# A change to a kernel

A Trainium2 kernel in raw Bass. Each change is traced through the code before it is run; then its result is given, and at the end why.

## The inputs

From the reference program:

~~~python
D_MODEL = 1024
BATCH = 1
SEQ = 512
DEPTH = 1
N_META = 16
HEAD_DIM = 64
SWA_Q_HEADS = D_MODEL // (2 * HEAD_DIM)
SWA_KV_HEADS = max(SWA_Q_HEADS // 4, 1)
SWA_GROUP = SWA_Q_HEADS // SWA_KV_HEADS
FOX_HEADS = D_MODEL // (2 * HEAD_DIM)
SWA_Q_W = SWA_Q_HEADS * HEAD_DIM
SWA_KV_W = SWA_KV_HEADS * HEAD_DIM
FOX_W = FOX_HEADS * HEAD_DIM
D_MIX = SWA_Q_W + FOX_W
OFF_QA = SWA_Q_W
OFF_KA = OFF_QA + SWA_KV_W
OFF_VA = OFF_KA + SWA_KV_W
OFF_QB = OFF_VA + FOX_W
OFF_KB = OFF_QB + FOX_W
OFF_VB = OFF_KB + FOX_W
D_PROJ = OFF_VB + FOX_HEADS
WINDOW = 128
BLOCK = 128
N_BUCKETS = 32
MAX_DISTANCE = 128
D_FF = -(-8 * D_MODEL // (3 * 256)) * 256
EPS = 1e-6
NEG_INF = -1e30
DEPTH_2 = 2
CONF_WIDTH = 512
CONF_KERNEL = 31
SC_WIDTH = 512
SC_KERNEL = 3
MLA_HEADS = 8
QK_NOPE = 64
QK_ROPE = 32
V_HEAD = 64
Q_LORA = 384
KV_LORA = 256
MLA_WIDTH = MLA_HEADS * V_HEAD
ROPE_THETA = 10000.0
Q_BLOCK = 128
N_BRANCH = 3
LN_EPS = 1e-5
RMS_EPS = 1e-6
ADA_SCALE = 0.5
def setup_inputs(seed=0):
    out = dict(first_inputs(seed))
    for name, value in second_inputs(seed + 1).items():
        if name != "x":
            out[name + "_2"] = value
    return out
def setup_inputs(seed=0):
    import zlib
    import numpy as np
    out = dict(_drawn_inputs(seed))
    spreads = {}
    factors = {'sinks': 8.0,
     'b_ada_2': 4.742,
     'conv_a_w_2': 3.335,
     'conv_a_b_2': 8.0,
     'ln_a_g_2': 8.0,
     'ln_a_b_2': 8.0,
     'w_a_out_2': 3.112,
     'q_norm_g_2': 8.0,
     'kv_norm_g_2': 8.0,
     'w_uq_2': 8.0,
     'w_ukv_2': 5.327,
     'w_c_out_2': 5.282}
    for name, (base, spread) in spreads.items():
        noise = np.random.default_rng([zlib.crc32(name.encode()), seed]).standard_normal(out[name].shape)
        drawn = base * np.exp(spread * noise) if base else spread * noise
        out[name] = __import__('jax').numpy.asarray(drawn.astype(out[name].dtype))
    for name, factor in factors.items():
        out[name] = (out[name] * factor).astype(out[name].dtype)
    return out
~~~

## The kernel

This version passes the check below. Parts that the changes do not touch are left out, as marked.

~~~python
import math
from contextlib import ExitStack
import numpy as np
import concourse.bass as bass
from concourse import mybir
ALU = mybir.AluOpType
ACT = mybir.ActivationFunctionType
AX = mybir.AxisListType
F32 = mybir.dt.float32
F32R = mybir.dt.float32r
I32 = mybir.dt.int32
P = 128
T = 512
NM = 16
D = 1024
KD = D // P
DH = 64
HEADS = 8
FF = 2816
KF = FF // P
NB = T // P
LAYERS = 2
# ... lines 23 to 26 left out
MLA_SCALE = (64 + 32) ** -0.5
# ... lines 28 to 31 left out
SLOT = 2048
NBUF = 3
# ... lines 34 to 38 left out
N_SLOTS = SLOTS1 + LAYERS * SLOTS2
ROW_W, ROW_M = 384, 272
ROW = ROW_W + ROW_M
V_BADA, V_CAW = 0, 24
V_CAB = V_CAW + KC * TAPS
V_LAG, V_LAB = V_CAB + KC, V_CAB + 2 * KC
# ... lines 45 to 54 left out
    def add(self, k=1):
        self.n += k
# ... lines 57 to 64 left out
class Chain:
    def __init__(self, eng, sem, base=0):
        self.eng, self.sem, self.base, self.n = eng, sem, base, 0
# ... lines 68 to 73 left out
    def link(self, ins):
        self.need(self.mark(ins))
TF1, TF2 = 3 + NB + 1 + 3 + 6 + 6 + KF + 2 * KD - 1, 68
FILL1 = (5 + 3 + 4 + 4 + KF + 1, 4 + 3 + 4 + 4 + KF + 1)
# ... lines 78 to 84 stand in the diff
HC = T // 2
SUM_ORDER = (0, 1, 2, 5, 3, 4)
OWN1, OWN2 = 130, 195
BATCHES = 2 * HEADS * 2
FOX_BATCHES = BATCHES // 2
S_Q2, S_QA, S_OF, S_OW = 6, 7, 9, 11
Q2_TILES, QA_TILES, OF_TILES = 2, 4, 8
DENSE_STEPS = KD * (Q2_TILES + QA_TILES) + 4 * OF_TILES
# ... lines 93 to 102 left out
def tiles_ended(j):
    return [dense_step(i)[0] for i in range(dense_until(j - 1), dense_until(j))
            if dense_step(i)[1] == dense_step(i)[2] - 1]
# ... lines 106 to 127 left out
def program(nc, a, out):
    ctx = ExitStack()
    with ctx:
        base = (nc.sbuf_base + 31) // 32 * 32
        at = [base]
        def sb_at(name, shape, dt, offset):
            assert offset + 4 * int(np.prod(shape[1:])) <= nc.sbuf_usable_end // 32 * 32, name
            return nc.alloc_sbuf_tensor_at(name, shape, dt, offset=offset)
        def sb(name, shape, dt=F32, offset=None):
            if offset is not None:
                at[0] = offset
            t = sb_at(name, shape, dt, at[0])
            at[0] += (4 * int(np.prod(shape[1:])) + 31) // 32 * 32
            return t
        def sem(name):
            return ctx.enter_context(nc.semaphore(name))
        h = sb("h", [P, KD, T])
        o_xh = at[0]
        Xh1 = sb("Xh1", [P, KD, NM + T], F32R)
        Xh = sb_at("Xh", [P, KD, T], F32R, o_xh)
        o_xl = at[0]
        Xl1 = sb("Xl1", [P, KD, NM + T], F32R)
        Xf1 = sb_at("Xf1", [P, KD, NM + T], F32, o_xl)
# ... lines 151 to 153 left out
        w_raw = sb("w_raw", [P, NBUF, SLOT])
# ... lines 155 to 157 left out
        ident = sb("ident", [P, P])
        ones = sb("ones", [P, P])
        mask = sb("mask", [P, NM + 384 + P])
        vec1 = sb("vec1", [P, 4 * KD])
        vec2 = sb("vec2", [P, LAYERS, NV2])
        ropec = sb("ropec", [P, 4])
        ada = sb("ada", [P, LAYERS * 24])
        eps = sb("eps", [P, 2])
        pos = sb_at("pos", [P, T], I32, at[0])
        rope_q = sb("rope_q", [P, T])
# ... lines 168 to 174 stand in the diff
        rinv = sb("rinv", [P, 4])
        esink = sb("esink", [P, 4])
# ... lines 177 to 181 left out
        bfb = sb("bfb", [P, 8])
# ... lines 183 to 185 left out
        ntab = sb("ntab", [33, 8])
# ... lines 187 to 191 left out
        Qb = sb("Qb", [P, HEADS, T])
        Qa = sb("Qa", [P, 4, T])
        o_kb = at[0]
        Kb = sb("Kb", [P, HEADS, NM + T])
        o_ka = at[0]
        at[0] += 4 * (NM + T)
        V = sb("V", [P, NB, 640])
        Vm = sb("Vm", [P, 640])
        y1 = sb_at("y1", [P, KD, T], F32, o_qb)
# ... lines 201 to 216 left out
        tabb_hi = sb("tabb_hi", [33, HEADS, P], F32R, offset=o_p)
        o_hot = at[0]
        onehot = sb("onehot", [33, ROW])
        onehot_r = sb_at("onehot_r", [33, ROW], F32R, o_hot)
        tabb_lo = sb("tabb_lo", [33, HEADS, P], F32R)
        assert at[0] <= o_end
        cum_tri = sb("cum_tri", [P, NM + T], offset=o_end)
# ... lines 224 to 230 stand in the diff
        fx = sb("fx", [P, NB + 1, 8])
        fa = sb("fa", [P, NB + 1, 8])
        ls = sb("ls", [P, NB + 1, 8])
        Ka = [sb_at("Ka0", [P, NM + T], F32, o_ka), sb("Ka1", [P, NM + T])]
# ... lines 235 to 262 left out
        va = tmp[:, :, :].rearrange("p a n -> p (a n)")[:, 0:NM + T]
# ... lines 264 to 287 left out
        def bank(b, n=T, p0=0, p1=P, c0=0):
            return ps[p0:p1, b * T + c0:b * T + c0 + n]
        def vec(L, c):
            return vec2[:, bass.ds(L, 1), c]
        B_O, B_ST = 6, 7
        def sum_banks(L, c):
            return (3, 4) if c == 0 else (0, 1) if L + 1 < LAYERS else (2, 5)
        def spread_banks(L, c):
            return (B_O, B_ST) if c == 0 else (0, 1) if L + 1 < LAYERS else (3, 4)
        LAT_BANK = (2, 3, 4, 5, 0, 6)
        VC_BANK = (4, 5, 0, 1)
        consts_in = sem("consts_in")
# ... lines 300 to 305 stand in the diff
        w_landed = [sem(f"w_landed{i}") for i in range(NBUF)]
        w_hi_done = sem("w_hi_done")
        w_lo_done = sem("w_lo_done")
        tile_full = sem("tile_full")
        slot_done = sem("slot_done")
        bank_read = [sem("bank_read0"), sem("bank_read1")]
        sq_ready = sem("sq_ready")
        sq_added = sem("sq_added")
        sum_full = sem("sum_full")
        factor_done = sem("factor_done")
        r_spread = sem("r_spread")
# ... lines 317 to 326 left out
        rt_done = sem("rt_done")
        t_ready = sem("t_ready")
        hi_done = sem("hi_done")
        lo_done = sem("lo_done")
        dve_own = sem("dve_own")
        act_own = sem("act_own")
# ... lines 333 to 340 stand in the diff
        f_biased = sem("f_biased")
        f_log = sem("f_log")
# ... lines 343 to 347 left out
        va_copied = sem("va_copied")
        va_turned = sem("va_turned")
        v_read = sem("v_read")
        rows_out = sem("rows_out")
        pads_zero = sem("pads_zero")
        rows_zero = sem("rows_zero")
        sink_done = sem("sink_done")
        tabb_done = sem("tabb_done")
# ... lines 356 to 402 left out
        scratch = nc.dram_tensor("bias_scratch", (HEADS, P * ROW + ROW), F32, kind="Internal").ap()
        block = ctx.enter_context(nc.Block())
        N_CONST = 6
# ... lines 406 to 415 stand in the diff
            for c in range(2):
                for i in range(4):
                    sp.wait_ge(ln_out, KD * c + 2 * i + 2)
                    sp.dma_start(out[:, 2 * i:2 * i + 2, HC * c:HC * (c + 1)],
                                 h[:, 2 * i:2 * i + 2, HC * c:HC * (c + 1)]).then_inc(out_done, 16)
            sp.wait_ge(out_done, 128)
        @block.gpsimd
        def _(pool):
            pool.dma_start(ident[:, :], a["ident"]).then_inc(first_in, 16)
            pool.dma_start(vec1[:, :], a["vec1"]).then_inc(first_in, 16)
            for i, pad in enumerate((Vm[:, :], PTm[:, :, :], Ka[0][DH:P, :], Ka[1][0:DH, :], Kb[DH:P, :, :])):
# ... lines 427 to 433 stand in the diff
            pool.dma_start(bfb[:, :], a["b_forget"].partition_broadcast(P)).then_inc(consts_in, 16)
            pool.dma_start(sinkb[:, :], a["sinks"].partition_broadcast(P)).then_inc(consts_in, 16)
            pool.dma_start(pos[:, :], a["positions"].partition_broadcast(P)).then_inc(pos_in, 16)
            def add_up(n, norm, tiles):
                if not (isinstance(norm, int) and norm == 0):
                    pool.wait_ge(consts_in, 16 * N_CONST)
                    pool.wait_ge(sum_full, norm)
                (first, s0, c0), (second, s1, c1) = tiles[:2]
                pool.wait_ge(s0, c0)
                pool.wait_ge(s1, c1)
                nc.gpsimd.tensor_tensor(acc[:, :], first, second, ALU.add).then_inc(sq_added, 2)
# ... lines 445 to 450 left out
            for i in range(2):
                heads = slice(HEADS // 2 * i, HEADS // 2 * (i + 1))
# ... lines 453 to 457 left out
            def skew(dst, c0, n):
                src = scratch[:, c0:c0 + P * (ROW - 1)].rearrange("h (p r) -> p h r", r=ROW - 1)[:, :, 0:n]
# ... lines 460 to 502 left out
        def _(pe):
# ... lines 504 to 508 left out
            def mm3(o_, whi, wlo, xhi, xlo, start, stop):
                nc.tensor.matmul(o_, whi, xhi, start=start, stop=False)
                nc.tensor.matmul(o_, whi, xlo, start=False, stop=False)
                return nc.tensor.matmul(o_, wlo, xhi, start=False, stop=stop)
# ... lines 513 to 537 left out
            def token_sums(norm, n_added, late, b):
                pe.wait_ge(sq_added, n_added)
                if norm:
                    pe.wait_ge(rt_done, norm)
                for t in range(NB):
                    last = nc.tensor.matmul(bank(b, 1, c0=t), acc[:, t * P:(t + 1) * P], ones[:, 0:1], start=t == 0,
                                            stop=not late and t == NB - 1)
                for i in late:
                    pe.wait_ge(sq_ready, KD * norm + i + 1)
                    for t in range(NB):
                        last = nc.tensor.matmul(bank(b, 1, c0=t), sq[:, i % 2, t * P:(t + 1) * P], ones[:, 0:1],
                                                start=False, stop=i == KD - 1 and t == NB - 1)
                last.then_inc(sum_full, 1)
            def spread(n, b):
                pe.wait_ge(factor_done, n)
                for t in range(NB):
                    last = nc.tensor.matmul(bank(b, P, c0=P * t), ri[:, t:t + 1].to_broadcast([P, P]), ident[:, :],
                                            start=True, stop=True)
                last.then_inc(r_spread, 1)
            def bias_row(hd):
                if hd:
                    pe.wait_ge(brow_done, hd)
                else:
                    pe.wait_ge(v_read, 1)
                    pe.wait_ge(tabb_done, 1)
                for o_, c in ((bank(4, ROW_W), slice(0, ROW_W)), (bank(5, ROW_M), slice(ROW_W, ROW))):
                    nc.tensor.matmul(o_, tabb_hi[:, hd, :], onehot_r[:, c], start=True, stop=False)
                    last = nc.tensor.matmul(o_, tabb_lo[:, hd, :], onehot_r[:, c], start=False, stop=True)
                last.then_inc(brow_full, 1)
            HALF = (NM + T) // 2
# ... lines 568 to 630 stand in the diff
                    if g == 3 and t % 2 == 0:
                        pe.wait_ge(bank_read[t // 2], fills.f[t // 2].val())
                    for kk in range(4):
                        k = 4 * (g - 3) + kk
                        whi, wlo = w(g, kk * T, T)
                        c = slice(NM + t * P, NM + (t + 1) * P)
                        last = mm3(bank(t), Xh1[:, k, c], Xl1[:, k, c],
                                   whi, wlo, k == 0, k == KD - 1)
                    if g == 4:
                        last.then_inc(tile_full, 1)
# ... lines 641 to 674 left out
            def swa_scores(j):
                i, kv = (j - FOX_BATCHES) // 4, j % 2
# ... lines 677 to 708 left out
            def values(j):
# ... lines 710 to 716 left out
                heads = []
# ... lines 718 to 905 left out
            def half_sum(L, c, i):
# ... lines 907 to 923 left out
                if i in (3, 4):
                    pe.wait_ge(sq_ready, SQ1 + SQUARES2 * (L + 1) - 6 + 2 * c + i)
                    last = block_sums(var_bank, sq[:, i - 3, :], c, False, i == 4)
                    if i == 4:
                        last.then_inc(sum_full, 1)
            def block_spread(b, col, c):
                for t in range(2):
                    last = nc.tensor.matmul(bank(b, P, c0=P * t), col[:, 2 * c + t:2 * c + t + 1].to_broadcast([P, P]),
                                            ident[:, :], start=True, stop=True)
                return last
            def mean_spread(L, c):
# ... lines 935 to 941 stand in the diff
                G = SLOTS1 + SLOTS2 * L
                nsum = NORM1 + NORM2 * L
# ... lines 944 to 1022 left out
                for hd in range(HEADS):
                    for b in range(NB):
                        if hd:
                            pe.wait_ge(pt2_done, U0 + (NB * (hd - 1) + b + 1))
                        rows, keys = slice(b * P, (b + 1) * P), slice(0, P * (b + 1))
# ... lines 1028 to 1119 left out
        def _(sc):
            def act_(o_, i_, f, **kw):
                return nc.scalar.activation(o_, i_, f, **kw)
# ... lines 1123 to 1129 stand in the diff
                last = act_(w_hi[:, g % NBUF, c], w_raw[:, g % NBUF, c], ACT.Copy)
                last.then_inc(w_hi_done, 4 if part is None else 1)
            def square(src, n, k, width=D):
                if not (isinstance(n, int) and n < 2):
                    sc.wait_ge(sq_added, n - 1)
                act_(sq[:, k % 2, :], src, ACT.Square, scale=width ** -0.5).then_inc(sq_ready, 1)
            def root(norm, e=0):
                sc.wait_ge(sum_full, norm + 1)
                act_(R[:, :], bank(B_ST), ACT.Sqrt, bias=eps[:, e:e + 1]).then_inc(rt_done, 1)
            def hi(dst, n, k, src=None):
                sc.wait_ge(t_ready, n + 1)
                act_(dst, tmp[:, k % 2, :] if src is None else src, ACT.Copy).then_inc(hi_done, 1)
            def full(tf, g, last):
                if last:
                    sc.wait_ge(slot_done, g + 1)
                else:
                    tf.add()
# ... lines 1147 to 1153 stand in the diff
            def bias_row(hd):
                sc.wait_ge(brow_full, hd + 1)
                act_(brow[:, hd, 0:ROW_W], bank(4, ROW_W), ACT.Copy)
                act_(brow[:, hd, ROW_W:ROW], bank(5, ROW_M), ACT.Copy).then_inc(brow_done, 1)
            def token_root(norm, b):
                sc.wait_ge(sum_full, norm + 1)
# ... lines 1160 to 1181 stand in the diff
            sc.wait_ge(pads_zero, 5)
            for kv in range(2):
                r = slice(DH * kv, DH * (kv + 1))
# ... lines 1185 to 1242 stand in the diff
                sc.wait_ge(max_done, j + 1)
                if j >= 2:
                    sc.wait_ge(t_full, j - 1)
                if j >= FOX_BATCHES:
                    i = batch_head(j) - HEADS
# ... lines 1248 to 1250 left out
                for i, (_, n, c0, r0) in enumerate(batch_columns(j)):
                    act_(Pr[:, j % 2, r0:r0 + n], ps[:, base + c0:base + c0 + n], ACT.Exp, scale=-1.0,
                         bias=nmax[:, k0 + i:k0 + i + 1], accum_out=rsum[:, k0 + i:k0 + i + 1]).then_inc(exp_done, 1)
            def turned_copy(j):
# ... lines 1255 to 1259 left out
                act_(PT[:, j % 2, 0:n], ps[:, c + 2 * P:c + 2 * P + n], ACT.Copy)
                act_(PTm[0:NM, j % 2, :], ps[0:NM, c:c + 2 * P], ACT.Copy).then_inc(pt_done, 1)
            def out_hi(i):
                sc.wait_ge(pv_done, 2 * (i + 1))
                if i == 4:
# ... lines 1265 to 1279 stand in the diff
            for j in range(BATCHES):
                if j % 2:
# ... lines 1282 to 1294 left out
            for s in range(S_OW, S_GU):
                for j in range(4):
# ... lines 1297 to 1302 left out
                    if n == 6:
                        slot_hi(S_GU + 1)
            token_root(1, B_ST)
            for j in range(KD):
                sc.wait_ge(t_ready, KD + j + 1)
                act_(Xh[:, j, :], h[:, j, :], ACT.Identity, scale=vec1[:, 2 * KD + j:2 * KD + j + 1]
                     ).then_inc(hi_done, 1)
# ... lines 1310 to 1316 stand in the diff
            def down_hi(q):
                if q >= 2:
                    sc.wait_ge(slot_done, q + (S_DOWN - 1))
                for kk in range(2):
                    act_(act_h[:, 2 * (q % 2) + kk, :], act[:, 2 * q + kk, :], ACT.Copy).then_inc(ah_done, 1)
# ... lines 1322 to 1337 left out
            def down_square(j, c):
                cs = slice(HC * c, HC * (c + 1))
                if c == 0:
                    full(tf, SLOTS1 - 1, False)
                    src = bank(j, HC)
                else:
# ... lines 1344 to 1347 left out
                    src = y[:, j, cs]
# ... lines 1349 to 1391 left out
            for L in range(LAYERS):
# ... lines 1393 to 1555 left out
                def half_x(j, c):
# ... lines 1557 to 1561 left out
                    else:
                        sc.wait_ge(x_norm, 2 * KD * (L + 1) + (KD * c + j + 1))
                        for dst in (Xf, Xh):
                            last = act_(dst[:, j, cs], h[:, j, cs], ACT.Identity, scale=lnp[:, 0, j:j + 1],
                                        bias=lnp[:, 1, j:j + 1])
# ... lines 1567 to 1599 left out
        def _(ve):
            own = Chain(ve, dve_own)
            def tt(o_, a_, b_, op):
                return nc.vector.tensor_tensor(o_, a_, b_, op)
            def ts(o_, a_, s1, s2, op0, op1=None):
                return nc.vector.tensor_scalar(o_, a_, s1, s2, op0, op1) if op1 is not None else \
                    nc.vector.tensor_scalar(o_, a_, s1, s2, op0)
            def stt(o_, a_, s_, b_, op0, op1):
                return nc.vector.scalar_tensor_tensor(o_, a_, s_, b_, op0, op1)
            def slot_lo(g, part=None):
                if g >= N_SLOTS:
                    return
                ve.wait_ge(w_hi_done, 4 * g + (4 if part is None else part + 1))
                c = slice(0, SLOT) if part is None else slice(part * SLOT // 4, (part + 1) * SLOT // 4)
                last = tt(w_lo[:, g % NBUF, c], w_raw[:, g % NBUF, c], w_hi[:, g % NBUF, c], ALU.subtract)
                last.then_inc(w_lo_done, 4 if part is None else 1)
            def rest(n, k, xh, xl, src=None):
                ve.wait_ge(hi_done, n + 1)
                tt(xl, tmp[:, k % 2, :] if src is None else src, xh, ALU.subtract).then_inc(lo_done, 1)
# ... lines 1619 to 1635 left out
            def full(tf, g, last):
                if last:
                    ve.wait_ge(slot_done, g + 1)
                else:
                    tf.add()
                    ve.wait_ge(tile_full, tf.val())
            tf = Tally()
            nc.vector.memset(eps[:, 0:1], 1e-6)
            nc.vector.memset(eps[:, 1:2], 1e-5)
            nc.vector.memset(ones[:, :], 1.0).then_inc(init_done, 1)
            nc.vector.memset(fx[:, NB, :], 0.0)
            ve.wait_ge(init_done, 1)
# ... lines 1648 to 1714 stand in the diff
            for part in (TWO_PI_1, TWO_PI_2, TWO_PI_3):
                own.link(stt(ang, cnt, -part, ang, ALU.mult, ALU.add))
            own.link(ts(ang, ang, ropec[:, 2:3], 3.1415925, ALU.add, ALU.min))
            ts(ang, ang, -3.1415925, None, ALU.max).then_inc(ang_done, 1)
            ve.wait_ge(cum_full, 1)
            nc.vector.tensor_copy(cum[:, 0:NM], bank(B_O, NM, 0, 8))
            own.link(nc.vector.tensor_copy(cum[:, NM:NM + T], bank(B_ST, T, 0, 8)))
            ts(ncum[:, 0:NM], cum[:, 0:NM], -1.0, None, ALU.mult).then_inc(cum_done, 1)
            ts(ncum[:, NM:NM + T], cum[:, NM:NM + T], -1.0, None, ALU.mult).then_inc(cum_done, 1)
            ve.wait_ge(rows_zero, 1)
            nc.vector.memset(Qb[64:66, :, :], 1.0).then_inc(rows_out, 1)
# ... lines 1726 to 1737 stand in the diff
                ve.wait_ge(s_full, j + 1)
                for i, (b, n, c0, _) in enumerate(batch_columns(j)):
# ... lines 1740 to 1765 left out
            def out_lo(i):
                ve.wait_ge(o_hi, i + 1)
                tt(ol[i], bank(B_O + i % 2), oh[i], ALU.subtract).then_inc(o_lo, 1)
            maxima(0)
            for j in range(BATCHES):
                normed(j)
                if j + 1 == FOX_BATCHES:
                    ve.wait_ge(bias_in, 64)
# ... lines 1774 to 1779 stand in the diff
                    out_lo(j // 4 - 1)
            out_lo(7)
            def add_y_square(j):
                ve.wait_ge(sq_ready, KD + j + 1)
                if j == 1:
                    ve.wait_ge(sum_full, 1)
                    tt(acc[:, :], sq[:, 0, :], sq[:, 1, :], ALU.add).then_inc(sq_added, 2)
                else:
                    ve.wait_ge(sq_added, KD + j)
                    tt(acc[:, :], acc[:, :], sq[:, j % 2, :], ALU.add).then_inc(sq_added, 1)
# ... lines 1790 to 1803 left out
            def raw_rest(j):
                ve.wait_ge(hi_done, KD + j + 1)
                stt(Xl[:, j, :], h[:, j, :], vec1[:, 2 * KD + j:2 * KD + j + 1], Xh[:, j, :], ALU.mult, ALU.subtract
                    ).then_inc(lo_done, 1)
            def add_square(j):
                ve.wait_ge(sq_ready, 2 * KD + j + 1)
                if j == 1:
                    tt(acc[:, :], sq[:, 0, :], sq[:, 1, :], ALU.add).then_inc(sq_added, 2)
                elif j > 1:
                    ve.wait_ge(sq_added, 2 * KD + j)
# ... lines 1814 to 1820 stand in the diff
                if j:
                    raw_rest(j - 1)
# ... lines 1823 to 1899 left out
            def down_roots(c):
                two = slice(2 * c, 2 * c + 2)
                ve.wait_ge(rt_done, 4 + c)
                nc.vector.reciprocal(ri[:, two], rs[:, two]).then_inc(factor_done, 1)
# ... lines 1904 to 1910 stand in the diff
                tt(h[:, j, cs], h[:, j, cs], tmp[:, j % 2, cs], ALU.add).then_inc(x_norm, 1)
            def down_rest(j, c):
                x_rest(KD * c + j, j, slice(HC * c, HC * (c + 1)))
# ... lines 1914 to 1961 left out
            for L in range(LAYERS):
                own = Chain(ve, dve_own, OWN1 + OWN2 * L)
# ... lines 1964 to 2024 left out
                def conv_taps(n):
                    for t, k in taps[:n]:
                        src = ain[:, t, k:k + T]
# ... lines 2028 to 2324 left out
    qa, ka, va, qb, kb, vb = 0, 512, 640, 768, 1280, 1792
# ... lines 2326 to 2334 left out
    heads = [np.concatenate([r(DH * i, DH), r(DH * (4 + i), DH)]) for i in range(4)]
    pair(w_in, qa + heads[0], qa + heads[1])
    pair(w_in, qa + heads[2], qa + heads[3])
    rows = np.concatenate([r(512, 512)] + heads)
    for r0 in (0, 512):
        for half in range(2):
# ... lines 2341 to 2385 left out
        for half in range(2):
# ... lines 2387 to 2401 left out
    arrays["wf"] = _tile(x["w_in"][0], np.arange(2304, 2312))
# ... lines 2403 to 2428 left out
~~~

## The check

Each version is built for the chip and then run in the instruction-level simulator with its race detector on. The run must end, and the outputs must be finite and agree with the reference within bounds. A version can fail by a data race, a semaphore race, a deadlock, NaN or inf, wrong values, a read of memory that it has not written, or a refusal by the build. The simulator fills memory that was never written with NaN and refuses most reads of bytes that still belong to an earlier tile.

## Change 1, to the kernel above

~~~diff
--- before.py
+++ after.py
@@ -78,7 +78,7 @@
 FILL2 = 56
 EARLY = KD // 2
 SQ1, SQ2 = 5 * KD, 5 + 2 * KC + EARLY + KD
-SPREADS1 = 5
+SPREADS1, FACTORS1 = 4, 5
 SQUARES2 = 5 + KC + KD + 2
 NORM1, NORM2 = 5, 7
 SP1, SP2 = 2 * KD, 5 + 3 * KC + KD
@@ -168,7 +168,9 @@
         o_sq = at[0]
         sq = sb("sq", [P, 2, T])
         acc = sb("acc", [P, T])
+        o_r = at[0]
         R = sb("R", [P, T])
+        Rx = sb_at("Rx", [P, NM + T], F32, o_r - 4 * NM)
         tmp = sb("tmp", [P, 2, T])
         nmax = sb("nmax", [P, 4])
         rsum = sb("rsum", [P, 4])
@@ -224,7 +226,7 @@
         metaT = sb("metaT", [P, KD, NM])
         sqm = sb("sqm", [P, KD, NM])
         accm = sb("accm", [P, NM])
-        Rm = sb("Rm", [P, NM])
+        ri1 = sb("ri1", [P, NB + 1])
         wf = sb("wf", [P, KD, 8])
         wf_hi = sb("wf_hi", [P, KD, 8], F32R)
         wf_lo = sb("wf_lo", [P, KD, 8], F32R)
@@ -300,6 +302,12 @@
         tables_in = sem("tables_in")
         first_in = sem("first_in")
         meta_in = sem("meta_in")
+        wf_in = sem("wf_in")
+        w0_in = [sem(f"w0_in{i}") for i in range(4)]
+        meta_hi = sem("meta_hi")
+        meta_lo = sem("meta_lo")
+        ri_done = sem("ri_done")
+        ka_copied = sem("ka_copied")
         logits_full = sem("logits_full")
         logits_read = sem("logits_read")
         x_in = [sem(f"x_in{i}") for i in range(4)]
@@ -333,8 +341,6 @@
         init_done = sem("init_done")
         meta_sq = sem("meta_sq")
         meta_sum = sem("meta_sum")
-        meta_full = sem("meta_full")
-        meta_rt = sem("meta_rt")
         wf_ready = sem("wf_ready")
         wf_split = sem("wf_split")
         f_full = sem("f_full")
@@ -406,10 +412,12 @@
         @block.sync
         def _(sp):
             for i in range(4):
+                quarter = slice(i * SLOT // 4, (i + 1) * SLOT // 4)
                 sp.dma_start(h[:, 2 * i:2 * i + 2, :], a["xT"][:, 2 * i:2 * i + 2, :]).then_inc(x_in[i], 16)
+                sp.dma_start(w_raw[:, 0, quarter], a["w"][0, :, quarter]).then_inc(w0_in[i], 16)
             def load(g):
                 sp.dma_start(w_raw[:, g % NBUF, :], a["w"][g, :, :]).then_inc(w_landed[g % NBUF], 16)
-            for g in range(N_SLOTS):
+            for g in range(1, N_SLOTS):
                 if g >= NBUF:
                     sp.wait_ge(slot_done, g - NBUF + 1)
                 load(g)
@@ -427,7 +435,7 @@
                 if i:
                     pool.wait_ge(pads_zero, i)
                 nc.gpsimd.memset(pad, 0.0).then_inc(pads_zero, 1)
-            pool.wait_ge(x_in[3], 16)
+            pool.wait_ge(w0_in[3], 16)
             for dst, src in ((mask, "mask"), (vec2, "vec2"), (ropec, "ropec"), (cum_tri, "cum_tri")):
                 view = dst[:, :, :] if len(dst.shape) == 3 else dst[:, :]
                 pool.dma_start(view, a[src]).then_inc(consts_in, 16)
@@ -568,63 +576,64 @@
             def joined(k, half):
                 c = slice(HALF * half, HALF * (half + 1))
                 return Xh1[:, k, c], Xl1[:, k, c]
-            def keys_tile(g, j, first_row):
+            def keys_tile(g, j, rows, last_row):
                 wait_fill(fills, j)
                 for k in range(KD):
-                    if k == 4:
-                        bias_row(first_row)
+                    if k in rows:
+                        bias_row(rows[k])
                     whi, wlo = w(g, k * 2 * P + j * P)
                     for half in range(2):
                         last = mm3(bank(2 * j + half, HALF), whi, wlo, *joined(k, half), k == 0, k == KD - 1)
                 last.then_inc(tile_full if j == 0 else slot_done, 1)
-                bias_row(first_row + 1)
+                bias_row(last_row)
             pe.wait_ge(init_done, 1)
             def warm_up(n, b):
                 for _ in range(n):
                     nc.tensor.matmul(bank(b, P), ones[:, :], ones[:, :], start=True, stop=True)
-            warm_up(16, 4)
-            pe.wait_ge(meta_sum, 1)
-            nc.tensor.matmul(bank(B_O, NM), ones[:, :], accm[:, :], start=True, stop=True).then_inc(meta_full, 1)
-            warm_up(8, 4)
-            token_sums(0, KD, (), B_ST)
-            warm_up(2, 4)
-            spread(1, 5)
-            warm_up(6, 4)
+            def first_sums():
+                pe.wait_ge(meta_sum, 1)
+                nc.tensor.matmul(bank(5, NM), ones[:, :], accm[:, :], start=True, stop=True)
+                pe.wait_ge(sq_added, KD)
+                nc.tensor.matmul(bank(4), ones[:, :], acc[:, :], start=True, stop=True).then_inc(sum_full, 1)
+            warm_up(14, 4)
             fills = Fills()
             for b in range(2):
                 fills.take(b)
             for k in range(KD):
                 pe.wait_ge(lo_done, k + 1)
                 split_ready(0, k // 2)
-                for j in range(2):
+                for j, half in ((0, 1), (1, 1), (0, 0), (1, 0)):
+                    if k == 0 and (j, half) == (0, 0):
+                        pe.wait_ge(meta_lo, 1)
                     whi, wlo = w(0, k * 2 * P + j * P)
-                    for half in range(2):
-                        last = mm3(bank(2 * j + half, HALF), whi, wlo, *joined(k, half), k == 0, k == KD - 1)
-                    if k == KD - 1:
+                    last = mm3(bank(2 * j + half, HALF), whi, wlo, *joined(k, half), k == 0, k == KD - 1)
+                    if k == KD - 1 and half == 0:
                         last.then_inc(tile_full if j == 0 else slot_done, 1)
             pe.wait_ge(wf_split, 1)
-            pe.wait_ge(meta_rt, 1)
             for half in range(2):
                 for k in range(KD):
+                    if half == 0 and k == 4:
+                        first_sums()
                     last = mm3(bank(B_O + half, HALF, 0, 8), wf_hi[:, k, :], wf_lo[:, k, :], *joined(k, half),
                                k == 0, k == KD - 1)
             last.then_inc(logits_full, 1)
+            pe.wait_ge(rt_done, 1)
             pe.wait_ge(va_copied, 1)
             for t in range(NB):
                 nc.tensor.transpose(bank(4, P, c0=P * t), va[:, NM + t * P:NM + (t + 1) * P], ident[:, :])
             nc.tensor.transpose(bank(5, P, 0, NM), va[:, 0:NM], ident[:, :]).then_inc(va_turned, 1)
             split_ready(1)
-            keys_tile(1, 0, 0)
+            keys_tile(1, 0, {}, 0)
             pe.wait_ge(logits_read, 1)
             for t in range(NB):
                 nc.tensor.transpose(bank(B_O, 8, c0=32 + 8 * t), cum[:, NM + t * P:NM + (t + 1) * P],
                                     ident[0:8, 0:8])
             nc.tensor.transpose(bank(B_O, 8, 0, NM, c0=32 + 8 * NB), cum[:, 0:NM], ident[0:8, 0:8]
                                 ).then_inc(f_full, 1)
-            keys_tile(1, 1, 2)
+            keys_tile(1, 1, {4: 1}, 2)
             split_ready(2)
-            keys_tile(2, 0, 4)
-            keys_tile(2, 1, 6)
+            keys_tile(2, 0, {4: 3}, 4)
+            keys_tile(2, 1, {3: 5, 6: 6}, 7)
             for g in (3, 4):
                 split_ready(g)
                 for t in range(NB):
@@ -935,7 +944,7 @@
                 pe.wait_ge(delta_done, 2 * L + c + 1)
                 block_spread(spread_banks(L, c)[0], delta, c).then_inc(m_spread, 1)
             def factor_spread(L, c):
-                pe.wait_ge(factor_done, SPREADS1 + 2 * L + c + 1)
+                pe.wait_ge(factor_done, FACTORS1 + 2 * L + c + 1)
                 block_spread(spread_banks(L, c)[1], ri, c).then_inc(r_spread, 1)
             for L in range(LAYERS):
                 fills = Fills(FILL1[0] + FILL2 * L, FILL1[1] + FILL2 * L)
@@ -1123,7 +1132,10 @@
             def slot_hi(g, part=None):
                 if g >= N_SLOTS:
                     return
-                sc.wait_ge(w_landed[g % NBUF], 16 * (g // NBUF + 1))
+                if g:
+                    sc.wait_ge(w_landed[g % NBUF], 16 * (g // NBUF + (1 if g % NBUF else 0)))
+                else:
+                    sc.wait_ge(w0_in[part], 16)
                 if g >= NBUF:
                     sc.wait_ge(slot_done, g - NBUF + 1)
                 c = slice(0, SLOT) if part is None else slice(part * SLOT // 4, (part + 1) * SLOT // 4)
@@ -1147,7 +1159,7 @@
                     sc.wait_ge(tile_full, tf.val())
             tf = Tally()
             sc.dma_start(metaT[:, :, :], a["metaT"]).then_inc(meta_in, 16)
-            sc.dma_start(wf[:, :, :], a["wf"]).then_inc(meta_in, 16)
+            sc.dma_start(wf[:, :, :], a["wf"]).then_inc(wf_in, 16)
             sc.dma_start(tab[0:32, :], a["rel_bias"]).then_inc(tables_in, 16)
             sc.dma_start(tab[32:33, :], a["outside"]).then_inc(tables_in, 16)
             sc.dma_start(onehot[:, :], a["onehot"]).then_inc(tables_in, 16)
@@ -1160,22 +1172,28 @@
                 act_(rs[:, :], bank(b, NB), ACT.Sqrt, bias=eps[:, 0:1]).then_inc(rt_done, 1)
             sc.wait_ge(init_done, 1)
             act_(warm[:, :], eps[:, 0:1], ACT.Sqrt)
-            for j in range(KD):
+            sc.wait_ge(first_in, 32)
+            def gained_hi(j):
                 sc.wait_ge(x_in[j // 2], 16)
-                square(h[:, j, :], j, j)
-                if j == 1:
-                    sc.wait_ge(meta_in, 32)
+                act_(Xh1[:, j, NM:NM + T], h[:, j, :], ACT.Identity, scale=vec1[:, j:j + 1]).then_inc(hi_done, 1)
+            def x_square(j):
+                act_(y1[:, j, :], h[:, j, :], ACT.Square, scale=D ** -0.5).then_inc(sq_ready, 1)
+            for i in range(4):
+                gained_hi(2 * i)
+                slot_hi(0, i)
+                gained_hi(2 * i + 1)
+                if i == 0:
+                    sc.wait_ge(t_ready, KD)
+                    act_(Xh1[:, :, 0:NM], Xf1[:, :, 0:NM], ACT.Copy).then_inc(meta_hi, 1)
                     act_(sqm[:, :, :], metaT[:, :, :], ACT.Square, scale=D ** -0.5).then_inc(meta_sq, 1)
+                elif i == 1:
+                    sc.wait_ge(wf_in, 16)
                     act_(wf_hi[:, :, :], wf[:, :, :], ACT.Copy).then_inc(wf_ready, 1)
-                if j == 5:
-                    sc.wait_ge(meta_full, 1)
-                    act_(Rm[:, :], bank(B_O, NM), ACT.Sqrt, bias=eps[:, 0:1]).then_inc(meta_rt, 1)
-            slot_hi(0, 0)
-            token_root(0, B_ST)
-            for part in range(1, 4):
-                slot_hi(0, part)
-            for j in range(KD):
-                hi(Xh1[:, j, :], j, j, Xf1[:, j, :])
+                    x_square(0)
+                elif i == 2:
+                    x_square(1)
+            for j in range(2, KD):
+                x_square(j)
             slot_hi(1)
             HALF = (NM + T) // 2
             full(tf, 0, False)
@@ -1185,58 +1203,43 @@
                 act_(Ka[kv][r, 0:HALF], bank(0, HALF, DH * kv, DH * (kv + 1)), ACT.Copy)
                 last = act_(Ka[kv][r, HALF:2 * HALF], bank(1, HALF, DH * kv, DH * (kv + 1)), ACT.Copy)
             last.then_inc(bank_read[0], 1)
+            sc.wait_ge(sum_full, 1)
+            act_(Rx[:, NM:NM + T], bank(4), ACT.Sqrt, bias=eps[:, 0:1])
+            act_(Rx[:, 0:NM], bank(5, NM), ACT.Sqrt, bias=eps[:, 0:1]).then_inc(rt_done, 1)
             full(tf, 0, True)
-            act_(va[:, 0:HALF], bank(2, HALF), ACT.Copy).then_inc(bank_read[1], 1)
-            act_(va[:, HALF:2 * HALF], bank(3, HALF), ACT.Copy).then_inc(va_copied, 1)
+            act_(va[:, 0:HALF], bank(2, HALF), ACT.Copy)
+            last = act_(va[:, HALF:2 * HALF], bank(3, HALF), ACT.Copy)
+            last.then_inc(bank_read[1], 1)
+            last.then_inc(va_copied, 1)
             slot_hi(2)
             sc.wait_ge(logits_full, 1)
             act_(cum[:, 0:HALF], bank(B_O, HALF, 0, 8), ACT.Copy)
             act_(cum[:, HALF:2 * HALF], bank(B_ST, HALF, 0, 8), ACT.Copy).then_inc(logits_read, 1)
-            def keys_read(s, j):
-                full(tf, s, j == 1)
-                for e in range(2):
-                    hd = 4 * (s - 1) + 2 * j + e
-                    for half in range(2):
-                        last = act_(Kb[0:DH, hd, HALF * half:HALF * (half + 1)],
-                                    bank(2 * j + half, HALF, DH * e, DH * (e + 1)), ACT.Copy)
-                last.then_inc(bank_read[j], 1)
             bias_row(0)
-            keys_read(1, 0)
-            bias_row(1)
+            tf.add(2)
             sc.wait_ge(f_biased, 2)
             act_(fa[:, :, :], fx[:, :, :], ACT.Abs).then_inc(act_own, 1)
             sc.wait_ge(act_own, 1)
             act_(fa[:, :, :], fa[:, :, :], ACT.Exp, scale=-1.0).then_inc(act_own, 1)
             sc.wait_ge(act_own, 2)
             act_(fa[:, :, :], fa[:, :, :], ACT.Ln, bias=ones[:, 0:1]).then_inc(f_log, 1)
+            bias_row(1)
             bias_row(2)
-            keys_read(1, 1)
-            bias_row(3)
             slot_hi(3)
-            bias_row(4)
-            keys_read(2, 0)
-            bias_row(5)
-            bias_row(6)
-            keys_read(2, 1)
-            bias_row(7)
+            for hd in range(3, HEADS):
+                bias_row(hd)
             slot_hi(4)
             slot_hi(5)
             sc.wait_ge(ang_done, 1)
             act_(rope_q[:, :], sq[:, 0, :], ACT.Sin).then_inc(rope_done, 1)
             tf.add(NB)
             sc.wait_ge(slot_done, 5)
-            act_(Vm[0:NM, P:P + T], bank(4, T, 0, NM), ACT.Copy).then_inc(bank_read[0], 1)
-            def queries_read(hd0, b):
-                for e in range(2):
-                    last = act_(Qb[0:DH, hd0 + e, :], bank(b, T, DH * e, DH * (e + 1)), ACT.Copy, scale=-0.125)
-                last.then_inc(bank_read[b], 1)
+            sc.wait_ge(ri_done, NB + 1)
+            act_(Vm[0:NM, P:P + T], bank(4, T, 0, NM), ACT.Identity, scale=ri1[0:NM, NB:NB + 1]
+                 ).then_inc(bank_read[0], 1)
             slot_hi(6)
-            sc.wait_ge(rows_out, 1)
-            for j in range(2):
-                full(tf, 5, j == 1)
-                queries_read(2 * j, j)
-                if j == 0:
-                    slot_hi(7)
+            slot_hi(7)
+            tf.add(1)
             def exps(j):
                 k0 = 2 * (j % 2)
                 base = 2 * T * (1 + j % 2)
@@ -1265,15 +1268,12 @@
                     sc.wait_ge(slot_done, S_OF)
                 act_(oh[i], bank(B_O + i % 2), ACT.Copy).then_inc(o_hi, 1)
             def dense_read(t):
-                last = t % 2 == 1 if t < Q2_TILES + QA_TILES else (t - Q2_TILES - QA_TILES) % 4 == 3
-                g = S_Q2 + t // 2 if t < Q2_TILES + QA_TILES else S_OF + (t - Q2_TILES - QA_TILES) // 4
-                full(tf, g, last)
-                if t < Q2_TILES:
-                    queries_read(4 + 2 * t, t % 2)
-                elif t < Q2_TILES + QA_TILES:
-                    act_(Qa[:, t - Q2_TILES, :], bank(t % 2), ACT.Copy, scale=-0.125).then_inc(bank_read[t % 2], 1)
-                else:
-                    act_(y1[:, t - Q2_TILES - QA_TILES, :], bank(t % 2), ACT.Copy).then_inc(bank_read[t % 2], 1)
+                if t < Q2_TILES + QA_TILES:
+                    tf.add(1 if t % 2 == 0 else 0)
+                    return
+                t -= Q2_TILES + QA_TILES
+                full(tf, S_OF + t // 4, t % 4 == 3)
+                act_(y1[:, t, :], bank(t % 2), ACT.Copy).then_inc(bank_read[t % 2], 1)
             sc.wait_ge(aug_in, 32)
             act_(warm[:, :], eps[:, 0:1], ACT.Exp)
             exps(0)
@@ -1310,7 +1310,7 @@
                 square(h[:, j, :], 2 * KD + j, j)
             slot_hi(S_GU + 2)
             token_root(2, B_ST)
-            sc.wait_ge(r_spread, 3)
+            sc.wait_ge(r_spread, 2)
             act_(R[:, :], bank(B_O), ACT.Copy).then_inc(r_copied, 1)
             sc.wait_ge(c_in, 16)
             act_(cact[:, :], cact[:, :], ACT.Silu).then_inc(cact_done, 1)
@@ -1648,67 +1648,99 @@
             def token_roots(norm):
                 ve.wait_ge(rt_done, norm + 1)
                 nc.vector.reciprocal(ri[:, :], rs[:, :]).then_inc(factor_done, 1)
+            def gained_rest(j):
+                ve.wait_ge(hi_done, j + 1)
+                stt(Xl1[:, j, NM:NM + T], h[:, j, :], vec1[:, j:j + 1], Xh1[:, j, NM:NM + T], ALU.mult, ALU.subtract
+                    ).then_inc(lo_done, 1)
+            ve.wait_ge(first_in, 32)
+            ve.wait_ge(meta_in, 16)
+            gains = vec1[:, 0:KD].rearrange("p (k o) -> p k o", o=1).to_broadcast([P, KD, NM])
+            tt(Xf1[:, :, 0:NM], metaT[:, :, :], gains, ALU.mult).then_inc(t_ready, KD)
+            for i in range(4):
+                gained_rest(2 * i)
+                slot_lo(0, i)
+                if i == 0:
+                    ve.wait_ge(meta_hi, 1)
+                    tt(Xl1[:, :, 0:NM], Xf1[:, :, 0:NM], Xh1[:, :, 0:NM], ALU.subtract).then_inc(meta_lo, 1)
+                gained_rest(2 * i + 1)
+                if i == 1:
+                    ve.wait_ge(meta_sq, 1)
+                    nc.vector.tensor_reduce(accm[:, :], sqm[:, :, :].rearrange("p k t -> p t k"), AX.X, ALU.add
+                                            ).then_inc(meta_sum, 1)
+            ve.wait_ge(wf_ready, 1)
+            tt(wf_lo[:, :, :], wf[:, :, :], wf_hi[:, :, :], ALU.subtract).then_inc(wf_split, 1)
             for j in range(1, KD):
                 ve.wait_ge(sq_ready, j + 1)
                 if j == 1:
-                    tt(acc[:, :], sq[:, 0, :], sq[:, 1, :], ALU.add).then_inc(sq_added, 2)
-                    ve.wait_ge(meta_sq, 1)
-                    nc.vector.tensor_reduce(accm[:, :], sqm[:, :, :].rearrange("p k t -> p t k"), AX.X, ALU.add
-                                            ).then_inc(meta_sum, 1)
+                    tt(acc[:, :], y1[:, 0, :], y1[:, 1, :], ALU.add).then_inc(sq_added, 2)
                 else:
                     ve.wait_ge(sq_added, j)
-                    tt(acc[:, :], acc[:, :], sq[:, j % 2, :], ALU.add).then_inc(sq_added, 1)
-            ve.wait_ge(wf_ready, 1)
-            tt(wf_lo[:, :, :], wf[:, :, :], wf_hi[:, :, :], ALU.subtract).then_inc(wf_split, 1)
-            ve.wait_ge(first_in, 32)
-            ve.wait_ge(meta_rt, 1)
-            own.link(nc.vector.reciprocal(Rm[:, :], Rm[:, :]))
-            for j in range(KD):
-                last = stt(Xf1[:, j, 0:NM], metaT[:, j, :], vec1[:, j:j + 1], Rm[:, :], ALU.mult, ALU.mult)
-            token_roots(0)
-            for part in range(2):
-                slot_lo(0, part)
-            ve.wait_ge(r_spread, 1)
-            for j in range(KD):
-                stt(Xf1[:, j, NM:NM + T], h[:, j, :], vec1[:, j:j + 1], bank(5), ALU.mult, ALU.mult).then_inc(t_ready, 1)
-                if j:
-                    rest(j - 1, 0, Xh1[:, j - 1, :], Xl1[:, j - 1, :], src=Xf1[:, j - 1, :])
-                if 1 <= j < 3:
-                    slot_lo(0, j + 1)
-            rest(KD - 1, 0, Xh1[:, KD - 1, :], Xl1[:, KD - 1, :], src=Xf1[:, KD - 1, :])
+                    tt(acc[:, :], acc[:, :], y1[:, j, :], ALU.add).then_inc(sq_added, 1)
             slot_lo(1)
+            ve.wait_ge(rt_done, 1)
+            nc.vector.reciprocal(Rx[:, :], Rx[:, :]).then_inc(factor_done, 1)
+            ve.wait_ge(factor_done, 1)
+            for t in range(NB + 1):
+                n, c0 = (P, NM + t * P) if t < NB else (NM, 0)
+                nc.vector.tensor_tensor_reduce(sq[0:n, 0, 0:n], Rx[0:n, c0:c0 + n], ident[0:n, 0:n], 1.0, 0.0, ALU.mult,
+                                               ALU.add, ri1[0:n, t:t + 1]).then_inc(ri_done, 1)
+            ve.wait_ge(va_turned, 1)
+            ve.wait_ge(pads_zero, 5)
+            ve.wait_ge(ri_done, NB + 1)
+            for t in range(NB):
+                ts(V[:, t, 0:P], bank(4, P, c0=P * t), ri1[:, t:t + 1], None, ALU.mult)
+            ts(Vm[0:NM, 0:P], bank(5, P, 0, NM), ri1[0:NM, NB:NB + 1], None, ALU.mult).then_inc(v_read, 1)
+            def keys_read(s, j):
+                if j == 0:
+                    ve.wait_ge(tile_full, s + 1)
+                else:
+                    ve.wait_ge(slot_done, s + 1)
+                for e in range(2):
+                    hd, r = 4 * (s - 1) + 2 * j + e, slice(DH * e, DH * (e + 1))
+                    for half in range(2):
+                        c = slice(HALF * half, HALF * (half + 1))
+                        last = tt(Kb[0:DH, hd, c], bank(2 * j + half, HALF, r.start, r.stop), Rx[r, c], ALU.mult)
+                last.then_inc(bank_read[j], 1)
+            def queries_read(hd0, b):
+                for e in range(2):
+                    r = slice(DH * e, DH * (e + 1))
+                    last = stt(Qb[0:DH, hd0 + e, :], bank(b, T, r.start, r.stop), -0.125, Rx[r, NM:NM + T],
+                               ALU.mult, ALU.mult)
+                last.then_inc(bank_read[b], 1)
+            HALF = (NM + T) // 2
             ve.wait_ge(tables_in, 16 * 3)
             own.link(ts(ntab[:, :], tab[:, :], -1.0, None, ALU.mult))
             nc.vector.tensor_copy(onehot_r[:, :], onehot[:, :])
-            for hd in range(HEADS):
-                t = ts(tabb_hi[:, hd, :], ones[0:33, :], ntab[:, hd:hd + 1], None, ALU.mult)
-            own.link(t)
-            for hd in range(HEADS):
-                last = stt(tabb_lo[:, hd, :], ones[0:33, :], ntab[:, hd:hd + 1], tabb_hi[:, hd, :],
-                           ALU.mult, ALU.subtract)
-            last.then_inc(tabb_done, 1)
-            ve.wait_ge(va_turned, 1)
-            ve.wait_ge(pads_zero, 5)
-            nc.vector.tensor_copy(V[:, :, 0:P], bank(4).rearrange("p (k q) -> p k q", k=NB))
-            nc.vector.tensor_copy(Vm[0:NM, 0:P], bank(5, P, 0, NM)).then_inc(v_read, 1)
+            heads = ntab[:, :].rearrange("p (h o) -> p h o", o=1).to_broadcast([33, HEADS, P])
+            own.link(nc.vector.tensor_copy(tabb_hi[:, :, :], heads))
+            tt(tabb_lo[:, :, :], heads, tabb_hi[:, :, :], ALU.subtract).then_inc(tabb_done, 1)
+            ve.wait_ge(bank_read[0], 1)
+            for kv in range(2):
+                r = slice(DH * kv, DH * (kv + 1))
+                tt(Ka[kv][r, :], Ka[kv][r, :], Rx[r, :], ALU.mult).then_inc(ka_copied, 1)
+            keys_read(1, 0)
             ve.wait_ge(consts_in, 16 * N_CONST)
             ts(nsink[:, :], sinkb[:, :], -1.0, None, ALU.mult).then_inc(nsink_done, 1)
             slot_lo(2)
             nc.vector.memset(Kb[64:66, :, :], 1.0)
             ve.wait_ge(f_full, 1)
             for t in range(NB):
-                last = tt(fx[:, t, :], bank(B_O, 8, c0=32 + 8 * t), bfb[:, :], ALU.add)
+                last = stt(fx[:, t, :], bank(B_O, 8, c0=32 + 8 * t), ri1[:, t:t + 1], bfb[:, :], ALU.mult, ALU.add)
             last.then_inc(f_biased, 1)
-            tt(fx[0:NM, NB, :], bank(B_O, 8, 0, NM, c0=32 + 8 * NB), bfb[0:NM, :], ALU.add).then_inc(f_biased, 1)
+            stt(fx[0:NM, NB, :], bank(B_O, 8, 0, NM, c0=32 + 8 * NB), ri1[0:NM, NB:NB + 1], bfb[0:NM, :],
+                ALU.mult, ALU.add).then_inc(f_biased, 1)
             ve.wait_ge(f_log, 1)
             stt(ls[:, :, :], fx[:, :, :], 0.0, fa[:, :, :], ALU.min, ALU.subtract).then_inc(ls_done, 1)
+            keys_read(1, 1)
             slot_lo(3)
+            keys_read(2, 0)
+            keys_read(2, 1)
             slot_lo(4)
             slot_lo(5)
             ang, cnt = sq[:, 0, :], sq[:, 1, :]
             ve.wait_ge(pos_in, 16)
-            own.link(nc.vector.tensor_copy(R[:, :], pos[:, :]))
-            own.link(ts(ang, R[:, :], ropec[:, 0:1], None, ALU.mult))
+            own.link(nc.vector.tensor_copy(tmp[:, 1, :], pos[:, :]))
+            own.link(ts(ang, tmp[:, 1, :], ropec[:, 0:1], None, ALU.mult))
             own.link(ts(cnt, ang, 1.0 / (2 * math.pi), ropec[:, 1:2], ALU.mult, ALU.add))
             own.link(ts(cnt, cnt, ROUND, None, ALU.add))
             own.link(ts(cnt, cnt, -ROUND, None, ALU.add))
@@ -1726,12 +1758,28 @@
             for t in range(NB):
                 tf.add()
                 ve.wait_ge(tile_full, 1 + 3 + t)
-                nc.vector.tensor_copy(V[:, t, P:P + T], bank(t)).then_inc(v_read, 1)
+                ts(V[:, t, P:P + T], bank(t), ri1[:, t:t + 1], None, ALU.mult).then_inc(v_read, 1)
             ve.wait_ge(rope_done, 1)
             own.link(ts(rope_q[:, :], rope_q[:, :], ropec[:, 3:4], None, ALU.mult))
             nc.vector.memset(rope_q[0:DH, :], 1.0).then_inc(ada_done, 1)
             slot_lo(6)
+            ve.wait_ge(tile_full, 8)
+            queries_read(0, 0)
             slot_lo(7)
+            ve.wait_ge(slot_done, 6)
+            queries_read(2, 1)
+            def dense_read(t):
+                if t >= Q2_TILES + QA_TILES:
+                    return
+                if t % 2 == 0:
+                    ve.wait_ge(tile_full, 9 + t // 2)
+                else:
+                    ve.wait_ge(slot_done, S_Q2 + t // 2 + 1)
+                if t < Q2_TILES:
+                    queries_read(4 + 2 * t, t % 2)
+                else:
+                    stt(Qa[:, t - Q2_TILES, :], bank(t % 2), -0.125, Rx[:, NM:NM + T], ALU.mult, ALU.mult
+                        ).then_inc(bank_read[t % 2], 1)
             def maxima(j):
                 k0 = 2 * (j % 2)
                 base = 2 * T * (1 + j % 2)
@@ -1774,6 +1822,8 @@
                     ve.wait_ge(nsink_done, 1)
                 if j + 1 < BATCHES:
                     maxima(j + 1)
+                for t in tiles_ended(j):
+                    dense_read(t)
                 if j - 1 in SPLITS:
                     slot_lo(*SPLITS[j - 1])
                 if j % 4 == 1 and j > 4:
@@ -1814,7 +1864,7 @@
                     tt(acc[:, :], acc[:, :], sq[:, j % 2, :], ALU.add).then_inc(sq_added, 1)
             token_roots(1)
             ve.sem_inc(sq_added, 1)
-            ve.wait_ge(r_spread, 2)
+            ve.wait_ge(r_spread, 1)
             for j in range(KD):
                 own.link(stt(tmp[:, j % 2, :], y1[:, j, :], vec1[:, KD + j:KD + j + 1], bank(5), ALU.mult, ALU.mult))
                 tt(h[:, j, :], h[:, j, :], tmp[:, j % 2, :], ALU.add).then_inc(t_ready, 1)
@@ -1904,7 +1954,7 @@
             def down_x(j, c):
                 cs = slice(HC * c, HC * (c + 1))
                 if j == 0:
-                    ve.wait_ge(r_spread, 4 + c)
+                    ve.wait_ge(r_spread, 3 + c)
                 if c == 0 and j % 2 == 0:
                     ve.wait_ge(even_y, j // 2 + 1)
                 own.link(stt(tmp[:, j % 2, cs], y[:, j, cs], vec1[:, 3 * KD + j:3 * KD + j + 1], bank(c, HC), ALU.mult, ALU.mult))
~~~

### Trace

1. Hunks in order.
   - Constants: `SPREADS1, FACTORS1 = 4, 5`.
   - Buffers: `Rx` starts 64 bytes below `R`. `Rm` (16 columns) becomes `ri1` (5 columns).
   - Semaphores: `wf_in`, `w0_in`, `meta_hi`, `meta_lo`, `ri_done` and `ka_copied` are new. `meta_full` and `meta_rt` go.
   - SP: slot 0 is loaded in quarters. Pool: waits for `w0_in[3]`.
   - PE: new `keys_tile` rows, `first_sums` in banks 4 and 5, new half order, the first spread removed, `FACTORS1` in `factor_spread`.
   - ACT: new `slot_hi` counts, `gained_hi`, squares in `y1`, square roots into `Rx`; key and query reads removed.
   - DVE: raw gained splits, `ri1` by `tensor_tensor_reduce`, scaled reads of K, Q, V and logits, the table built by broadcast, positions in `tmp[:, 1, :]`, `dense_read`, `r_spread` waits lowered by one.

2. Slot loads. Slot 0 no longer raises `w_landed[0]`. The new wait is `16 * (g // NBUF + (1 if g % NBUF else 0))`: g=1 gives 16, g=3 gives 16, g=6 gives 32 (loads 3 and 6), g=7 gives 48 (loads 1, 4 and 7). Slot 0 waits `w0_in[part]` at 16, one semaphore per DMA. These counts match.

3. Does the meta part of `Xl1` have its data? `Xf1` and `Xl1` share bytes. DVE writes `Xf1[:, :, 0:NM]` after `meta_in` and `first_in`, raising `t_ready` by 8. ACT copies it to `Xh1` and raises `meta_hi`. DVE waits `meta_hi` and subtracts in place. At k=0, PE runs both half 1 tiles, which start at column 264, and then has `pe.wait_ge(meta_lo, 1)` before half 0. ACT's read of `metaT` is behind `t_ready`. Token splits touch columns from 16 up, so they are disjoint.

4. Sums. ACT squares into `y1` eight times, so `sq_ready` is 8. DVE takes `sq_added` to 2, then to 8 at j=7. `first_sums` waits `KD` and raises `sum_full` once, on the second matmul, after bank 5's. ACT reads banks 4 and 5 and raises `rt_done`. PE has `pe.wait_ge(rt_done, 1)` before its transposes overwrite them. `Rx[:, 0:NM]` lies over `acc[:, 496:512]`, whose PE read ended before `sum_full`. That overlap closes.

5. Does the `y1` write meet another writer? `y1` is placed at `o_qb`, as its name and size suggest over `Qb`. Pool's `rows_zero` clear stands in lines left out, so its order against the squares cannot be read. DVE's own `Qb` writes follow its last `y1` read. This stays open as a risk.

6. Factors. `Rx` holds the same sum on every partition, because `ones` is the stationary operand. The identity product picks column c0+p on partition p, so `ri1[p, t]` is that token's factor. DVE waits `factor_done` before reading its own reciprocal and `ri_done` at 5 before using `ri1`. This respects the Trainium skill's VectorE page, which says DRAIN does not make a same-engine read safe. The scaled reads use PSUM plus SBUF operands that start on the same partition.

7. Fill counts. `tile_full` reads 1, 2, 3 for slots 0 to 2, 4 to 7 for V, 8 for slot 5, then 9, 10, 11. DVE waits `s + 1`, `1 + 3 + t`, 8 and `9 + t // 2`. ACT's tally runs 1, +2=3, +4=7, +1=8, then three more to 11. `bank_read[0]` gets ACT 1, DVE 2 and 3, and ACT 4 for `Vm`. DVE waits for 1 before its first increment, and `slot_done` 5 orders the fourth.

8. Early cycle check. `keys_tile(1, 0, {}, 0)` raises `tile_full` before `bias_row(0)`, which needs `v_read` and `tabb_done`; DVE reaches both before `keys_read(1, 0)`. ACT computes the log before `bias_row(1)`. PE raises `f_full` before it needs `brow_done` 2. Rows 3 to 7 go out in order, each waiting for ACT's previous copy. No cycle is visible here.

9. Factor and spread counts. The `Rx` reciprocal raises `factor_done` to 1 in place of `token_roots(0)`, so factors stay at 5. One `r_spread` is gone, and the waits become 1, 2 and `3 + c`. `FACTORS1` keeps the factor wait at 5 + 2L + c + 1. These match.

10. DVE's own chain is another absolute count. Before the loop there is `own = Chain(ve, dve_own)`. Inside the loop there is `own = Chain(ve, dve_own, OWN1 + OWN2 * L)`, with `OWN1, OWN2 = 130, 195` unchanged. Does the change keep the number of links before the loop?
   - Removed: `own.link(nc.vector.reciprocal(Rm...))`, `own.link(t)` and two position links (copy and first scale). That is four.
   - Added: `own.link(nc.vector.tensor_copy(tabb_hi...))` and two position links. That is three.
   - The new `Rx` reciprocal uses `factor_done`, the reductions use `ri_done`, and K, Q and V reads use bank and `v_read` semaphores. None raises `dve_own`.

   The net is one link fewer.

11. Consequence. `link` is `self.need(self.mark(ins))`: mark an instruction, then wait for that mark. The bodies of `mark` and `need` are left out, but the base argument is an absolute offset of the count. If the passing kernel has exactly 130 marks by layer 0, the new one has 129. If the program is built with that mismatch, layer 0's first own link raises `dve_own` to 130 and waits for 131. The next mark would come from an instruction queued behind that wait on the same engine, so it never comes. Could the 130 have had slack? A base above the true count would have stopped the old kernel, and one below would have left its waits meeting earlier marks. Hence 130 was presumably exact. The complete set of old links is not printed, so the total cannot be summed.

12. Remaining places. ACT's two `act_own` links are unchanged. `ka_copied` has no printed waiter, but `Ka` is scaled before DVE's later bank reads. `last` takes two `then_inc` calls; the Trainium skill does not say whether an instruction can carry two. `tmp[:, 1, :]` is written after `va_turned`. `ri1` is smaller than `Rm`, so space does not grow.

13. Weighing. The early counts close. The unprinted `Qb` clear and the double increment are only possible faults. The chain base follows from the printed links: one `dve_own` increment was removed while `OWN1` stayed 130. The forecast is that VectorE stops at its first own link in layer 0 and the other engines wait on it for ever.

Verdict before the run: it deadlocks (chance of passing: 23 in 100).

### Result

The version was refused by the build.

~~~text
AssertionError: I-9815: 2 semaphore updates (bank_read1, va_copied) on one instruction; bass accepts 1. The compiler would reject va_copied. Put va_copied on a later instruction.
  line 2475, in kernel: program(nc, a, out)
  line 1128, in program: @block.scalar
  line 1213, in _: last.then_inc(va_copied, 1)
~~~

## Why change 1 failed

Another version passed the same check. Against the failing version:

~~~diff
--- before.py
+++ after.py
@@ -84,7 +84,7 @@
 SP1, SP2 = 2 * KD, 5 + 3 * KC + KD
 HC = T // 2
 SUM_ORDER = (0, 1, 2, 5, 3, 4)
-OWN1, OWN2 = 130, 195
+OWN1, OWN2 = 129, 195
 BATCHES = 2 * HEADS * 2
 FOX_BATCHES = BATCHES // 2
 S_Q2, S_QA, S_OF, S_OW = 6, 7, 9, 11
@@ -1207,10 +1207,8 @@
             act_(Rx[:, NM:NM + T], bank(4), ACT.Sqrt, bias=eps[:, 0:1])
             act_(Rx[:, 0:NM], bank(5, NM), ACT.Sqrt, bias=eps[:, 0:1]).then_inc(rt_done, 1)
             full(tf, 0, True)
-            act_(va[:, 0:HALF], bank(2, HALF), ACT.Copy)
-            last = act_(va[:, HALF:2 * HALF], bank(3, HALF), ACT.Copy)
-            last.then_inc(bank_read[1], 1)
-            last.then_inc(va_copied, 1)
+            act_(va[:, 0:HALF], bank(2, HALF), ACT.Copy).then_inc(bank_read[1], 1)
+            act_(va[:, HALF:2 * HALF], bank(3, HALF), ACT.Copy).then_inc(va_copied, 1)
             slot_hi(2)
             sc.wait_ge(logits_full, 1)
             act_(cum[:, 0:HALF], bank(B_O, HALF, 0, 8), ACT.Copy)
@@ -1682,7 +1680,7 @@
             ve.wait_ge(factor_done, 1)
             for t in range(NB + 1):
                 n, c0 = (P, NM + t * P) if t < NB else (NM, 0)
-                nc.vector.tensor_tensor_reduce(sq[0:n, 0, 0:n], Rx[0:n, c0:c0 + n], ident[0:n, 0:n], 1.0, 0.0, ALU.mult,
+                nc.vector.tensor_tensor_reduce(sq[0:n, t // NB, t % NB * P:t % NB * P + n], Rx[0:n, c0:c0 + n], ident[0:n, 0:n], 1.0, 0.0, ALU.mult,
                                                ALU.add, ri1[0:n, t:t + 1]).then_inc(ri_done, 1)
             ve.wait_ge(va_turned, 1)
             ve.wait_ge(pads_zero, 5)
~~~

The fault is in ACT's copy of the `va` banks. `last = act_(va[:, HALF:2 * HALF], bank(3, HALF), ACT.Copy)` is followed by `last.then_inc(bank_read[1], 1)` and `last.then_inc(va_copied, 1)`, so one activation carries two semaphore updates. The message gives the rule: "2 semaphore updates (bank_read1, va_copied) on one instruction; bass accepts 1." The assertion is raised at the second call, while the scalar block is being built. No wait is ever evaluated.

The repair puts `bank_read[1]` on the copy of bank 2 and `va_copied` on the copy of bank 3. Each instruction then has one update, which cures the fault.

The first update now comes before bank 3 has been read, as in the kernel before the change. PE is still held by `pe.wait_ge(va_copied, 1)`, which stands before `keys_tile(1, 1, {4: 1}, 2)` refills banks 2 and 3, so the bank 3 read stays ordered.

On a chip. The build refuses this version, so no program exists and nothing reaches a chip.

The trace in hindsight. Step 12 reached the cause and passed over it: "the Trainium skill does not say whether an instruction can carry two." Step 13 then called it only possible and ranked it below a hang at run time. A refusal by the build precedes any hang, so it had to be ranked first or settled. The diff itself hinted at it. The old code put `bank_read[1]` and `va_copied` on two copies, and every other printed instruction carries at most one `then_inc`. `keys_tile` even chooses between `tile_full` and `slot_done` for its one update.

Step 10's net of one link fewer looks sound. The printed links fall by one while `OWN1` stays 130, and the passing version has 129, so it lacks that second fault. The second fault was not run.

Step 6 checked the reads of `ri1` but not the scratch output: all five reductions write `sq[0:n, 0, 0:n]`, overlapping, with no wait between them. That was likely a further race, not run.

To carry over. When a change to a raw kernel merges or moves semaphore increments, count the `then_inc` calls on each instruction, including calls made through a variable such as `last`. This builder accepts one per instruction and refuses a second before any hang can appear.
